# A change to a kernel

A Trainium2 kernel in raw Bass. Each change is traced through the code before it is run; then its result is given, and at the end why.

## The inputs

From the reference program:

~~~python
D_MODEL = 1024
BATCH = 1
SEQ = 256
DEPTH = 2
HEAD_DIM = 64
SCALE = HEAD_DIM ** -0.5
ROPE_THETA = 10000.0
NORM_EPS = 1e-5
BAND = 128
A_HEADS = 8
A_KV_HEADS = 2
A_GROUP = A_HEADS // A_KV_HEADS
CMP_BLOCK = 32
CMP_STRIDE = 16
CMP_HIDDEN = 256
SEL_BLOCK = 64
SEL_TOPK = 16
NSA_WINDOW = 512
NSA_QBLOCK = 64
N_BRANCH = 3
B_HEADS = 8
B_KV_HEADS = 2
B_GROUP = B_HEADS // B_KV_HEADS
B_WINDOW = 128
C_HEADS = 16
C_PATTERNS = ((128, 1), (512, 4), (2048, 16))
A_Q = A_HEADS * HEAD_DIM
A_KV = A_KV_HEADS * HEAD_DIM
A_GATES = A_HEADS * N_BRANCH
B_Q = B_HEADS * HEAD_DIM
B_KV = B_KV_HEADS * HEAD_DIM
EVEN_IN = A_Q + 6 * A_KV + A_GATES + B_Q + 2 * B_KV
EVEN_MIX = A_Q + B_Q
ODD_IN = 3 * C_HEADS * HEAD_DIM
ODD_MIX = C_HEADS * HEAD_DIM
FFN_HIDDEN = -(-8 * D_MODEL // (3 * 256)) * 256
N_EVEN = (DEPTH + 1) // 2
N_ODD = DEPTH // 2
D_HEAD = 64
GRID_W = 64
Q_BLOCK = 128
RMS_EPS = 1e-6
H_A = D_MODEL // (2 * D_HEAD)
WIN_R = 8
WIN_C = 16
H_B = D_MODEL // (2 * D_HEAD)
def setup_inputs(seed=0):
    out = dict(first_inputs(seed))
    for name, value in second_inputs(seed + 1).items():
        if name != "x":
            out[name + "_2"] = value
    return out
def setup_inputs(seed=0):
    import zlib
    import numpy as np
    out = dict(_drawn_inputs(seed))
    spreads = {}
    factors = {'attn_norm': 4.511,
     'final_norm': 2.747,
     'cmp_pe_k': 8.0,
     'cmp_pe_v': 7.512,
     'sinks': 6.771,
     'gq_a_2': 6.423,
     'gk_a_2': 6.609,
     'rpb_a_2': 3.394,
     'gq_b_2': 8.0,
     'gk_b_2': 8.0,
     'g_cq_2': 8.0,
     'g_ckv_2': 5.942,
     'gq_c_2': 8.0,
     'gk_c_2': 8.0,
     'gq_d_2': 13.576,
     'lam_q1_2': 36.768,
     'lam_k1_2': 64.0,
     'lam_q2_2': 2.699,
     'lam_k2_2': 37.957,
     'gk_d_2': 4.001,
     'g_sub_d_2': 8.0}
    for name, (base, spread) in spreads.items():
        noise = np.random.default_rng([zlib.crc32(name.encode()), seed]).standard_normal(out[name].shape)
        drawn = base * np.exp(spread * noise) if base else spread * noise
        out[name] = __import__('jax').numpy.asarray(drawn.astype(out[name].dtype))
    for name, factor in factors.items():
        out[name] = (out[name] * factor).astype(out[name].dtype)
    return out
~~~

## The kernel

This version passes the check below. Parts that the changes do not touch are left out, as marked.

~~~python
import numpy as np
import concourse.bass as bass
from concourse import mybir
from contextlib import ExitStack
F32 = mybir.dt.float32
F32R = mybir.dt.float32r
BF16 = mybir.dt.bfloat16
ALU = mybir.AluOpType
ACT = mybir.ActivationFunctionType
AX = mybir.AxisListType
P = 128
T = 256
NT = T // P
D = 1024
KT = D // P
HD = 64
SCALE = HD ** -0.5
FFN = 2816
FT = FFN // P
NEG = -1.0e30
EPS_1, EPS_2 = 1e-5, 1e-6
MLA_D = 96
LAM_INIT = 0.8 - 0.6 * float(np.exp(-0.3))
CMP = T // 16 - 1
UNIT = 1024
RING = 8
AHEAD = 4
def cut(lo, hi):
    return [(a, min(512, hi - a)) for a in range(lo, hi, 512)]
COLS = {
# ... lines 31 to 41 left out
    def chunk(name, c, tiles, width):
        per = max(k for k in (1, 2, 4, 8) if k * width <= UNIT and tiles % k == 0)
        for k in range(0, tiles, per):
            out.append((name, c, k, per, width))
    def projection(name, which=None):
        tok, feat = COLS[name]
        for c, (_, w) in enumerate(tok + feat):
            if which is None or c in which:
                chunk(name, c, KT, w)
    def ffn(layer):
        for c in range(FT // 2):
            chunk(f"gu{layer}", c, KT, 512)
        for c in range(FT):
            chunk(f"down{layer}", c, 1, D)
# ... lines 56 to 71 left out
UNITS = stream()
FIRST, LAST = {}, {}
# ... lines 74 to 88 left out
NORM_HI = {"norm0": 0, "norm1": 4, "norm2": 8, "norm3": 12, "norm5": 16, "norm6": 20}
STAGES = ("attn0", "attn1", "attn2", "attn3")
INST0 = {"attn0": 0, "attn1": 24, "attn2": 40, "attn3": 56}
PAIR0 = {"attn0": 0, "attn1": 8, "attn2": 16, "attn3": 24}
LAG = 2
TAIL = 4
# ... lines 95 to 99 left out
TABLE_COLS = _c
# ... lines 101 to 106 left out
GAIN_COLS = _c
def net(nc, a, out):
    ctx = ExitStack()
    sems = {}
    def sem(name):
        if name not in sems:
            sems[name] = ctx.enter_context(nc.semaphore(name))
        return sems[name]
    BASE = 16896
    cursor = [BASE]
    def place(name, shape, dtype=F32, at=None):
        size = 2 if dtype == BF16 else 4
        for n in shape[1:]:
            size *= n
        where = cursor[0] if at is None else at
        t = nc.alloc_sbuf_tensor_at(name, shape, dtype, offset=where)
        if at is None:
            cursor[0] = where + (size + 31) // 32 * 32
        return t
# ... lines 126 to 132 left out
    table = place("table", [P, TABLE_COLS])
    gains = place("gains", [P, GAIN_COLS])
# ... lines 135 to 140 left out
    w2 = place("w2", [P, 2, 192])
    pe_sb = place("pe_sb", [P, 2, 16])
    gsub = place("gsub", [P, 1])
# ... lines 144 to 149 left out
    hA = place("hA", [P, NT, D])
# ... lines 151 to 165 left out
    ps = ctx.enter_context(nc.psum_tensor("ps", [P, 8, 512], F32))
    TB, OB, SUM = 4, 6, 3
    OF = (SUM, 0)
    tab = lambda n: table[:, TAB[n][0]:TAB[n][0] + TAB[n][1]]
    ident = tab("ident")
    rt = lambda n, w: tab(n).rearrange("p (t s d) -> p t s d", t=NT, s=2, d=w)
    rope, rope_q, rope_ax = rt("rope", HD), rt("rope_q", HD), rt("rope_ax", HD)
# ... lines 173 to 178 left out
    z0, z1, z2, z3 = zw(2072), zw(3072), zw(2304), zw(1952)
    gT = z[:, 4608:6656].rearrange("p (k t) -> p k t", k=KT)
    heads = lambda ap, w=HD: ap.rearrange("p t (h d) -> p t h d", d=w)
# ... lines 182 to 240 left out
    LANDED = []
    for n in range(len(UNITS)):
        LANDED.append((LANDED[n - RING] if n >= RING else 0) + 16 * len(unit_parts(n)))
    def halves(n):
        _, _, _, ks, w = UNITS[n]
        return tuple(t[:, n % RING, 0:ks * w].rearrange("p (k n) -> p k n", k=ks) for t in (w_hi, w_lo))
    PREP = {
# ... lines 248 to 256 left out
    BLOCK = {s: {key: n for n, key in enumerate(blocks)} for s, blocks in PREP.items()}
    def source(kind, i, t):
        if kind in ("cmp", "ks", "kw", "bk"):
            h = {"cmp": 0, "ks": 4, "kw": 6, "bk": 8}[kind] + i
            return extra[:, t * 1280 + h * P:t * 1280 + (h + 1) * P]
        if kind == "kb":
            return extra[:, 3072 + (t * 2 + i) * P:3072 + (t * 2 + i + 1) * P]
        w, buf, lo = {"qp": (P, z0, 0), "qr": (P, hA, 0), "bq": (P, z0, 1304), "q": (P, z1, 0), "k": (P, z1, 1024),
                      "qa": (P, z2, 0), "ka": (P, z2, 512), "qb": (P, z2, 1536), "qd": (P, z3, 416),
                      "kd": (P, z3, 928), "qc": (MLA_D, lo_q, 0), "kc": (MLA_D, hA, 0)}[kind]
        return buf[:, t, lo + i * w:lo + (i + 1) * w]
    def pair_row(stage, kind, h):
        lo = HD * (h % 2)
        return reg[lo:lo + HD, BLOCK[stage][kind, h // 2], :]
    def dup_row(stage, kind, h, like):
        lo = HD * (like % 2)
        return reg[lo:lo + HD, BLOCK[stage][kind, h], :]
    def mask_passes(m):
        return lambda t: [(ident_b[:, :], mask_b[:, m, P * t:P * t + P * (t + 1)])]
    def count_passes(t):
        return [(ident_r[:, :], logc[:, part, P * t:P * t + P * (t + 1)]) for part in range(2)]
    def bias_passes(h):
        def f(t):
            row = bias_na[:, h, 2 - 2 * t, 63:64]
            return [(ident, bass.AP(row.tensor, row.offset, [row.ap[0], [64, 4], [-1, 64]]))]
        return f
    def instances(stage):
        out = []
        if stage == "attn0":
            for h in range(8):
                for br, (kk, vlo) in enumerate((("ks", 896), ("kw", 1152))):
                    out.append(dict(q=pair_row("prep0", "qr", h), k=dup_row("prep0", kk, h // 4, h),
                                    bias=mask_passes(0), v=(z0, vlo + HD * (h // 4), HD), causal=True, half=h % 2,
                                    pair=h // 2, first=False, last=br == 1, gate=(h, br + 1)))
            for h in range(8):
                out.append(dict(q=pair_row("prep0", "bq", h), k=dup_row("prep0", "bk", h // 4, h),
                                bias=mask_passes(1), v=(z0, 1944 + HD * (h // 4), HD), causal=True, half=h % 2,
                                pair=4 + h // 2, first=True, last=True, sink=h))
        if stage == "attn1":
# ... lines 296 to 318 left out
    INST = {s: instances(s) for s in STAGES}
# ... lines 320 to 323 left out
    def inst_pair(stage, e):
        return PAIR0[stage] + INST[stage][e]["pair"]
    def gated(stage, e):
        return stage == "attn2" or stage == "attn3" and e >= 8
    def prods(stage, p):
        return p - PAIR0["attn2"] + 1 if stage == "attn2" else 8 + p - PAIR0["attn3"] - 3
    def lows(p):
        return p + 1 if p < 24 else p - 3
    def mix_tile(stage, p):
        k = p - PAIR0[stage]
        return k if stage != "attn3" else (k + 4) % 8
    def bank_taken(p):
        if p < 16:
            return mix_lo, lows(p)
        if 24 <= p < 28:
            return mix_hi, p + 1
        return mix_prod, prods("attn2" if p < 24 else "attn3", p)
    def column(kt, t, causal):
        if causal:
            return {(0, 0): 0, (0, 1): P, (1, 1): 2 * P}[kt, t]
        return kt * T + t * P
    def next_units(stage):
        return FIRST[{"attn0": "w_out_e", "attn1": "w_out_o", "attn2": "w_out_e_2", "attn3": "w_out_o_2"}[stage], 0]
    POOL_UNITS = [(next_units("attn0"), next_units("attn0") + RING)]
    POOL_UNITS += [(next_units(st) + AHEAD, next_units(st) + RING) for st in STAGES[1:]]
    NORM_G = [("attn_norm", 0), ("ffn_norm", 0), ("attn_norm", 1), ("ffn_norm", 1), ("final_norm", 0),
              ("norm_e_2", 0), ("norm_o_2", 0)]
    def norm_dst(stage):
        def f(buf, k):
            t, k4 = k // 2, 4 * (k % 2)
            return buf[:, k4:k4 + 4, t * P:(t + 1) * P]
        return f
# ... lines 356 to 372 left out
    def _(pool):
        g = nc.gpsimd
        chain = [0]
        def link(ins):
            chain[0] += 1
            ins.then_inc(sem("pool_chain"), 1)
            pool.wait_ge(sem("pool_chain"), chain[0])
        def power(name, o, i, n):
            pool.wait_ge(sem(name + "_ms"), 1)
            g.tensor_tensor(o, i, halfs[:, 0:n], ALU.pow).then_inc(sem(name + "_rstd"), 1)
        def split(n):
            lo, hi = POOL_UNITS[n]
            pool.wait_ge(lo_ready, lo)
            for u in range(lo, hi):
                pool.wait_ge(hi_ready, u + 1)
                size = UNITS[u][3] * UNITS[u][4]
                g.tensor_tensor(w_lo[:, u % RING, 0:size], w_raw[:, u % RING, 0:size],
                                w_hi[:, u % RING, 0:size].bitcast(F32), ALU.subtract).then_inc(lo_ready, 1)
        def norm_power(k):
            for t in range(NT):
                pool.wait_ge(sem(f"norm{k}_ms"), t + 1)
                g.tensor_tensor(rstd[:, t:t + 1], ms[:, t:t + 1], halfs[:, 0:1], ALU.pow)\
                 .then_inc(sem(f"norm{k}_rstd"), 1)
        link(g.memset(halfs, -0.5))
        norm_power(0)
        g.memset(extra[:, 2560:3072], 0.0).then_inc(sem("zeros"), 1)
        pool.wait_ge(t_filled, FILL["norm0"] + 4)
        g.memset(hA[:, :, 512:1024], 0.0).then_inc(sem("zeros"), 1)
        for t in range(NT):
            pool.wait_ge(acc_free[t], DENSE["w_in_e"] + 2)
            src = z0[:, t, 512:768].rearrange("p (h d) -> p h d", d=HD)
            for c in range(2):
                ins = g.tensor_copy(kd[:, t, 0:4, c, :], src)
        ins.then_inc(sem("cmp_dup"), 1)
        split(0)
        norm_power(1)
        norm_power(2)
        split(1)
        norm_power(3)
        for t in range(NT):
            for k in (4, 5):
                pool.wait_ge(sem(f"norm{k}_ms"), t + 1)
                g.tensor_tensor(rstd[:, t:t + 1], ms[:, t:t + 1], halfs[:, 0:1], ALU.pow)\
                 .then_inc(sem(f"norm{k}_rstd"), 1)
        rp = a["rpb_a_2"]
        n_bias = 0
        for half in range(2):
            for u in range(6):
                dr = u - 2 - half
                src = bass.AP(rp.tensor, rp.offset + (dr + 7) * 31 + 15 - 63, [[1, 64], [15 * 31, 8], [1, 64]])
                pool.dma_start(bias_na[64 * half:64 * half + 64, :, u, :], src).then_inc(sem("bias_in"), 16)
                n_bias += 16
        pool.wait_ge(sem("bias_in"), n_bias)
        def window(h):
            for half in range(2):
                part = bias_na[64 * half:64 * half + 64, h]
                lo = part[:, :, 16:64]
                link(g.affine_select(out=lo, in_=lo, compare_op=ALU.is_ge, fill=NEG, base=8 + 47,
                                     pattern=[[0, 6], [-1, 48]], channel_multiplier=-1))
                hi = part[:, :, 0:48]
                link(g.affine_select(out=hi, in_=hi, compare_op=ALU.is_ge, fill=NEG, base=7 - 63,
                                     pattern=[[0, 6], [1, 48]], channel_multiplier=1))
            pool.sem_inc(sem("bias_ready"), 1)
        power("qa", hrs[:, 0:16], hss[:, 0:16], 16)
        window(0)
# ... lines 438 to 450 left out
        split(3)
        pool.wait_ge(sem("gsub_ready"), 1)
        for t in range(NT):
            pool.wait_ge(acc_free[t], DENSE["gate_o"] + 4)
        gd = gT[:, 4:8, :].rearrange("p (f h) t -> p f (h t)", f=2)
        link(g.tensor_scalar(gd, gd, gsub[:, 0:1], None, ALU.mult))
        for hf in range(2):
            pool.wait_ge(mix_hi, PAIR0["attn3"] + 2 * hf + 2)
            if hf == 0:
                link(g.memset(ones, 1.0))
            link(g.tensor_tensor(od_sq[:, hf, :], odp[:, hf, :], odp[:, hf, :], ALU.mult))
            pool.sem_inc(sem("od_sq"), 1)
        pool.wait_ge(sem("od_ms"), 1)
        g.tensor_tensor(od_rstd, od_rstd, halfs[:, 0:8], ALU.pow).then_inc(sem("od_rstd"), 1)
        g.tensor_tensor(odp, odp, gd, ALU.mult).then_inc(sem("od_gated"), 1)
    @block.scalar
    def _(act):
        n = nc.scalar
        split_to = [0]
        def split(upto):
            for u in range(split_to[0], min(upto, len(UNITS))):
                act.wait_ge(slot_full[u % RING], LANDED[u])
                if u >= RING:
                    act.wait_ge(units_used, u - RING + 1)
                size = UNITS[u][3] * UNITS[u][4]
                n.activation(w_hi[:, u % RING, 0:size], w_raw[:, u % RING, 0:size], ACT.Copy).then_inc(hi_ready, 1)
            split_to[0] = max(split_to[0], min(upto, len(UNITS)))
        def load_gain(k, wait, dst=None):
            name, r = NORM_G[k]
            src = a[name][r:r + 1, :] if name != "final_norm" else a[name].rearrange("(o n) -> o n", o=1)
            if wait is not None:
                act.wait_ge(sem(f"norm{wait}_h"), 4)
            act.dma_start(gb[:, :] if dst is None else dst, src.partition_broadcast(P))\
               .then_inc(sem(f"gain{k}_in"), 16)
        def square(k, t, c, ready, count):
            act.wait_ge(ready, count)
            cols = slice(c * 512, c * 512 + 512)
            n.activation(hA[:, t, cols], x[:, t, cols], ACT.Square, scale=D ** -0.5,
                         accum_out=ss[:, 2 * t + c:2 * t + c + 1]).then_inc(sem(f"norm{k}_ss"), 1)
        def squares_out(name, k):
            for c in range(2):
                for t in range(NT):
                    square(k, t, c, acc_free[t], DENSE[name] + c + 1)
        def squares_down(layer, k):
            for t in range(NT):
                for c in range(2):
                    square(k, t, c, acc_free[t], DENSE[f"down{layer}"] + c + 1)
        def norm_high(stage):
            for k in range(4):
                f = FILL[stage] + k
                act.wait_ge(t_filled, f + 1)
                n.activation(norm_dst(stage)(hT_hi, k), ps[:, TB + f % 2, :].rearrange("p (b t) -> p b t", b=4),
                             ACT.Copy).then_inc(t_hi, 1)
        def drain(stage, fills):
            for k in fills:
                f = FILL[stage] + k
                if f % 2 == 0:
                    act.wait_ge(t_filled, f + 1)
                    rows = MLA_D if stage == "prep3" and k >= 4 else P
                    n.activation(reg[0:rows, 2 * k:2 * k + 2, :].rearrange("p b t -> p (b t)"),
                                 ps[0:rows, TB, :], ACT.Copy).then_inc(t_drained[0], 1)
        def take(name, c, dst, dense=None, done=None):
            d = DENSE[name] + c if dense is None else dense
            act.wait_ge(units_used, done)
            lo, w = dst[1:]
            n.activation(dst[0][:, 0, lo:lo + w], ps[:, 2 * (d % 2), 0:w], ACT.Copy).then_inc(acc_free[0], 1)
        def chunk(name, c, buf):
            done = LAST[name, c]
            split(done + AHEAD)
            take(name, c, (buf, *COLS[name][0][c]), done=done)
        def gate_chunks(name, which, dense):
            for g, c in enumerate(which):
                done = LAST[name, c]
                split(done + AHEAD)
                act.wait_ge(units_used, done)
                for b in range(4):
                    d = dense + 2 * g + b // 2
                    n.activation(gT[:, 4 * g + b, :], ps[:, 2 * (d % 2) + b % 2, 0:T], ACT.Silu)\
                     .then_inc(acc_free[b % 2], 1)
# ... lines 530 to 571 left out
                e = s - LAG - (3 if gated(stage, s - LAG - 3) else 2)
                if 0 <= e < len(inst) and inst[e]["ends"]:
                    mix_high(stage, e)
                if s >= 3 and s % 2:
                    split(base + min(RING, (0 if stage == "attn0" else AHEAD) + (s - 1) // 2))
                if stage == "attn3" and s in (18, 19):
                    hf = s - 18
                    act.wait_ge(sem("od_normed"), hf + 1)
                    n.activation(hT_hi[:, 4 + 2 * hf:6 + 2 * hf, :].rearrange("p h t -> p (h t)"), odp[:, hf, :],
                                 ACT.Copy).then_inc(sem("od_hi"), 1)
        def mix_high(stage, e):
            p = inst_pair(stage, e)
            if stage in ("attn0", "attn1"):
                act.wait_ge(pv_done, INST0[stage] + e + 1)
                src = ps[:, OB + p % 2, 0:T]
            elif stage == "attn3" and p - PAIR0[stage] < 4:
                k = p - PAIR0[stage]
                act.wait_ge(pv_done, INST0[stage] + e + 1)
                n.activation(od[:, k, :], ps[:, OB + p % 2, 0:T], ACT.Copy).then_inc(mix_hi, 1)
                return
            else:
                act.wait_ge(mix_prod, prods(stage, p))
                src = tmp[:, (p % 2) * T:(p % 2) * T + T]
            n.activation(hT_hi[:, mix_tile(stage, p), :], src, ACT.Copy).then_inc(mix_hi, 1)
        act.dma_start(table[:, :], a["tables"]).then_inc(sem("table_in"), 16)
        load_gain(0, None)
        act.dma_start(gains[:, :], a["gains"].partition_broadcast(P)).then_inc(sem("gains_in"), 16)
        for s, name in ((0, "cmp_k_w2"), (1, "cmp_k_w2"), (2, "cmp_v_w2")):
            act.dma_start(w2[:, :, s * 64:s * 64 + 64], a[name][0].rearrange("(f p) n -> p f n", p=P))\
               .then_inc(sem("small_in"), 16)
        act.dma_start(pe_sb[:, 0, :], a["cmp_pe_k"]).then_inc(sem("small_in"), 16)
        act.dma_start(pe_sb[:, 1, :], a["cmp_pe_v"]).then_inc(sem("small_in"), 16)
        act.dma_start(gsub[:, :], a["g_sub_d_2"].rearrange("o n -> n o")).then_inc(sem("small_in"), 16)
        for t in range(NT):
            for c in range(2):
                square(0, t, c, sem(f"x{t}_in"), 16)
        split(4)
        act.wait_ge(sem("table_in"), 16)
        n.activation(ident_b[:, :], ident, ACT.Copy)
        n.activation(ident_r[:, :], ident, ACT.Copy)
        n.activation(mask_b[:, :, :], masks[:, 0:2, :], ACT.Copy)
        n.activation(logc[:, 0, :], masks[:, 2, :], ACT.Copy).then_inc(sem("narrow"), 1)
        norm_high("norm0")
        load_gain(1, 0)
        chunk("w_in_e", 0, z0)
        chunk("w_in_e", 1, z0)
        drain("prep0", range(0, 4))
        chunk("w_in_e", 2, z0)
        drain("prep0", range(4, 7))
        act.wait_ge(acc_free[1], DENSE["w_in_e"] + 3)
        n.activation(small[:, 200:248].rearrange("p (t n) -> p t n", t=2), z0[:, :, 1280:1304], ACT.Exp, scale=-1.0)\
         .then_inc(sem("gate_exp"), 1)
        chunk("w_in_e", 3, z0)
        drain("prep0", range(7, 8))
        chunk("w_in_e", 4, z0)
        done = LAST["cmp_k_w1", 0]
        split(done + AHEAD)
        act.wait_ge(units_used, done)
        n.activation(h1[:, 0:256], ps[0:32, H1, 0:256], ACT.Silu).then_inc(sem("h1"), 1)
        done = LAST["cmp_v_w1", 0]
        split(done + AHEAD)
        act.wait_ge(units_used, done)
        n.activation(h1[:, 256:512], ps[0:32, H1 + 1, 0:256], ACT.Silu).then_inc(sem("h1"), 1)
        drain("prep0", range(8, 11))
        act.wait_ge(sem("cmp_shift"), 1)
        n.activation(cexp, cexp, ACT.Exp).then_inc(sem("cmp_exp"), 1)
        attention("attn0")
        def projection_out(name):
            for c in range(2):
                split(LAST[name, c] + AHEAD)
        projection_out("w_out_e")
        squares_out("w_out_e", 1)
        norm_high("norm1")
        load_gain(2, 1)
        ffn(0)
        squares_down(0, 2)
        norm_high("norm2")
        load_gain(3, 2)
        for c in range(6):
            chunk("w_qkv_o", c, z1)
# ... lines 652 to 655 left out
        squares_out("w_out_o", 3)
        norm_high("norm3")
        load_gain(5, 3)
        load_gain(4, 3, dst=gain_final)
        ffn(1)
        for t in range(NT):
            for c in range(2):
                square(4, t, c, acc_free[t], DENSE["down1"] + c + 1)
            for c in range(2):
                square(5, t, c, sem("norm4_h"), 2 * t + c + 1)
        norm_high("norm5")
        load_gain(6, 5)
        def squares(name, src, count):
            act.wait_ge(sem(name + "_in"), 1)
            n.activation(tmp_heads(src), src, ACT.Square).then_inc(sem(name + "_sq"), 1)
        chunk("w_in_e_2", 0, z2)
        squares("qa", heads(z2[:, :, 0:512]), 8)
        chunk("w_in_e_2", 1, z2)
        squares("ka", heads(z2[:, :, 512:1024]), 8)
        chunk("w_in_e_2", 2, z2)
        drain("prep2", range(0, 2))
        chunk("w_in_e_2", 3, z2)
        squares("qb", heads(z2[:, :, 1536:2048]), 8)
        drain("prep2", range(2, 4))
        chunk("w_in_e_2", 4, z2)
        squares("kb", heads(z2[:, :, 2048:2176]), 2)
        gate_chunks("w_in_e_2", (5, 6), DENSE["gate_e"])
        drain("prep2", range(4, 7))
        attention("attn2")
        projection_out("w_out_e_2")
        squares_out("w_out_e_2", 6)
        norm_high("norm6")
        chunk("w_in_o_2", 0, z3)
        chunk("w_in_o_2", 1, z3)
        squares("qd", heads(z3[:, :, 416:928]), 8)
        for k in range(2):
            f = FILL["lora"] + k
# ... lines 693 to 695 left out
        chunk("w_in_o_2", 2, z3)
        squares("kd", heads(z3[:, :, 928:1440]), 8)
        split(LAST["w_cq_b_2", 0] + AHEAD)
        act.wait_ge(units_used, LAST["w_cq_b_2", 0])
# ... lines 700 to 711 left out
        drain("prep3", range(0, 4))
        for name, src in (("qc", heads(lo_q, MLA_D)), ("kc", kcat)):
            act.wait_ge(sem(name + "_in"), 1)
            n.activation(tmp_heads(src), src, ACT.Square).then_inc(sem(name + "_sq"), 1)
# ... lines 716 to 720 left out
    def _(dve):
# ... lines 722 to 724 left out
        def link(ins):
            chain[0] += 1
            ins.then_inc(sem("dve_chain"), 1)
            dve.wait_ge(sem("dve_chain"), chain[0])
        def signal(ins, name, k=1):
            ins.then_inc(sem(name), 1)
            dve.wait_ge(sem(name), k)
        def split(upto):
            for lo, hi in POOL_UNITS:
                if split_to[0] == lo and upto > lo:
                    split_to[0] = hi
                    if upto > hi:
                        dve.wait_ge(lo_ready, hi)
            for u in range(split_to[0], min(upto, len(UNITS))):
                dve.wait_ge(hi_ready, u + 1)
                size = UNITS[u][3] * UNITS[u][4]
                v.tensor_tensor(w_lo[:, u % RING, 0:size], w_raw[:, u % RING, 0:size],
                                w_hi[:, u % RING, 0:size].bitcast(F32), ALU.subtract).then_inc(lo_ready, 1)
            split_to[0] = max(split_to[0], min(upto, len(UNITS)))
        def stats(k, t, eps, pieces):
            dve.wait_ge(sem(f"norm{k}_ss"), pieces)
            v.scalar_tensor_tensor(out=ms[:, t:t + 1], in0=ss[:, 2 * t:2 * t + 1], scalar=eps,
                                   in1=ss[:, 2 * t + 1:2 * t + 2], op0=ALU.add, op1=ALU.add)\
             .then_inc(sem(f"norm{k}_ms"), 1)
        def scale(k, t, q, dst=None, g=None):
            dve.wait_ge(sem(f"norm{k}_rstd"), t + 1)
            if t == 0 and q == 0:
                dve.wait_ge(sem(f"gain{k}_in"), 16)
            cols = slice(q * 512, q * 512 + 512)
            v.scalar_tensor_tensor(out=(hA if dst is None else dst)[:, t, cols], in0=x[:, t, cols],
                                   scalar=rstd[:, t:t + 1], in1=(gb if g is None else g)[:, cols],
                                   op0=ALU.mult, op1=ALU.mult).then_inc(sem(f"norm{k}_h"), 1)
        def low(stage, k):
            f = FILL[stage] + k
            dve.wait_ge(t_hi, NORM_HI[stage] + k + 1)
            dst = norm_dst(stage)
            v.tensor_tensor(dst(hT_lo, k), ps[:, TB + f % 2, :].rearrange("p (b t) -> p b t", b=4),
                            dst(hT_hi, k).bitcast(F32), ALU.subtract).then_inc(t_drained[f % 2], 1)
        def norm_first(k, eps, pieces):
            stats(k, 0, eps, pieces)
            scale(k, 0, 0)
            scale(k, 0, 1)
        def norm_second(k, eps):
            stage = f"norm{k}"
            stats(k, 1, eps, 4)
            low(stage, 0)
            scale(k, 1, 0)
            low(stage, 1)
            scale(k, 1, 1)
            low(stage, 2)
            low(stage, 3)
        def drain(stage, fills):
            for k in fills:
                f = FILL[stage] + k
                if f % 2:
                    dve.wait_ge(t_filled, f + 1)
                    rows = MLA_D if stage == "prep3" and k >= 4 else P
                    v.tensor_copy(reg[0:rows, 2 * k:2 * k + 2, :].rearrange("p b t -> p (b t)"),
                                  ps[0:rows, TB + 1, :]).then_inc(t_drained[1], 1)
        def wait_taken(name, count):
            for t in range(NT):
                dve.wait_ge(acc_free[t], DENSE[name] + count)
        def take(d, buf, lo, w, done):
            dve.wait_ge(units_used, done)
            v.tensor_copy(buf[:, 1, lo:lo + w], ps[:, 2 * (d % 2) + 1, 0:w]).then_inc(acc_free[1], 1)
        def chunk(name, c, buf):
            done = LAST[name, c]
            split(done + AHEAD)
            take(DENSE[name] + c, buf, *COLS[name][0][c], done)
            wait_taken(name, c + 1)
        def add(name, t, c):
            d = DENSE[name] + c
            cols = slice(c * 512, c * 512 + 512)
            v.tensor_tensor(x[:, t, cols], x[:, t, cols], ps[:, 2 * (d % 2) + t, :], ALU.add)\
             .then_inc(acc_free[t], 1)
        def added(name, t):
            dve.wait_ge(acc_free[t], DENSE[name] + 2)
        def add_down(layer, t):
            name = f"down{layer}"
            if t == 0:
                dve.wait_ge(sem("down_first"), layer + 1)
            else:
                dve.wait_ge(units_used, LAST[name, FT - 1])
            add(name, t, 0)
            add(name, t, 1)
            added(name, t)
        def rotate(src, dst_list, rt_, H, half):
            t_ = tm(H, 2 * half)
            cos, sin = rt_[:, :, 0, :], rt_[:, :, 1, :]
            sh = [P, NT, H, half]
            v.tensor_tensor(t_[:, :, :, 0:half], src[:, :, :, half:2 * half],
                            bc(sin[:, :, 0:half].unsqueeze(2), sh), ALU.mult)
            link(v.tensor_tensor(t_[:, :, :, half:2 * half], src[:, :, :, 0:half],
                                 bc(sin[:, :, half:2 * half].unsqueeze(2), sh), ALU.mult))
            first = dst_list[0]
            link(v.tensor_tensor(first, src, bc(cos.unsqueeze(2), [P, NT, H, 2 * half]), ALU.mult))
            for dst in reversed(dst_list):
                link(v.tensor_tensor(dst, first, t_, ALU.add))
# ... lines 823 to 886 left out
                link(v.tensor_tensor(fac[:, i, :], fac[:, i, :], gates[:, :, h, br], ALU.mult))
            if it.get("lam"):
                link(v.tensor_tensor(fac[:, i, :], fac[:, i, :], bc(lam[:, 2:3], [P, 2]), ALU.mult))
            w = P if it["causal"] else T
            v.tensor_scalar(prob[:, i % 3, 0:w], prob[:, i % 3, 0:w], fac[:, i, 0:1], None, ALU.mult)
            v.tensor_scalar(prob[:, i % 3, 256:512], prob[:, i % 3, 256:512], fac[:, i, 1:2], None, ALU.mult)\
             .then_inc(probs_ready, 1)
        def mix_product(stage, e):
            p = inst_pair(stage, e)
            dve.wait_ge(pv_done, INST0[stage] + e + 1)
            if prods(stage, p) > 2:
                dve.wait_ge(mix_lo, lows(p) - 2)
            v.tensor_tensor(tmp[:, (p % 2) * T:(p % 2) * T + T], ps[:, OB + p % 2, 0:T], gT[:, mix_tile(stage, p), :],
                            ALU.mult).then_inc(mix_prod, 1)
        def mix_low(stage, e):
            p = inst_pair(stage, e)
            if 24 <= p < 28:
                return
            src = tmp[:, (p % 2) * T:(p % 2) * T + T] if gated(stage, e) else ps[:, OB + p % 2, 0:T]
            dve.wait_ge(mix_hi, p + 1)
            k = mix_tile(stage, p)
            v.tensor_tensor(hT_lo[:, k, :], src, hT_hi[:, k, :].bitcast(F32), ALU.subtract).then_inc(mix_lo, 1)
        norm_first(0, EPS_1, 2)
        norm_second(0, EPS_1)
        split(4)
        dve.wait_ge(sem("narrow"), 1)
        link(v.tensor_tensor(logc[:, 1, :], masks[:, 2, :], logc[:, 0, :].bitcast(F32), ALU.subtract))
        chunk("w_in_e", 0, z0)
        rotate(heads(z0[:, :, 0:512]), [heads(hA[:, :, 0:512])], rope_q, 8, 32)
        dve.sem_inc(sem("q0_ready"), 1)
        chunk("w_in_e", 1, z0)
        rotate(heads(z0[:, :, 768:896]), [kd[:, :, 4:6, 0, :], kd[:, :, 4:6, 1, :]], rope, 2, 32)
        dve.sem_inc(sem("ks_ready"), 1)
        drain("prep0", range(0, 4))
        chunk("w_in_e", 2, z0)
        rotate(heads(z0[:, :, 1024:1152]), [kd[:, :, 6:8, 0, :], kd[:, :, 6:8, 1, :]], rope, 2, 32)
        dve.sem_inc(sem("kw_ready"), 1)
        drain("prep0", range(4, 7))
        dve.wait_ge(t_drained[0], (FILL["prep0"] + 6 + 1) // 2)
        dve.wait_ge(t_drained[1], (FILL["prep0"] + 6) // 2)
        dve.wait_ge(sem("small_in"), 96)
        bt32 = tmp[:, 0:1024].rearrange("p (s l n) -> p s l n", s=2, l=16)
        link(v.memset(tmp[:, 0:1024], 0.0))
        for s in range(2):
            for u in range(2):
                for l2 in range(2):
                    pr = slice(64 * l2, 64 * l2 + 64)
                    blk = reg[pr, BLOCK["prep0"]["cmp", 2 * s + u], :]
                    src = bass.AP(blk.tensor, blk.offset + l2, [blk.ap[0], [2, 16], [16, CMP]])
                    ins = v.tensor_tensor(bt32[pr, s, :, u * CMP:(u + 1) * CMP], src,
                                          bc(pe_sb[pr, s, :].unsqueeze(2), [64, 16, CMP]), ALU.add)
        link(ins)
        link(v.tensor_copy(bt_hi[:, :, :, :], bt32))
        signal(v.tensor_tensor(bt_lo[:, :, :, :], bt32, bt_hi[:, :, :, :].bitcast(F32), ALU.subtract), "blocks")
        chunk("w_in_e", 3, z0)
        rotate(heads(z0[:, :, 1304:1816]), [heads(z0[:, :, 1304:1816])], rope_q, 8, 32)
        rotate(heads(z0[:, :, 1816:1944]), [kd[:, :, 8:10, 0, :], kd[:, :, 8:10, 1, :]], rope, 2, 32)
        dve.sem_inc(sem("b_ready"), 1)
        drain("prep0", range(7, 8))
        chunk("w_in_e", 4, z0)
        link(v.tensor_scalar(nsink, sinks, -1.0, None, ALU.mult))
        dve.wait_ge(sem("gate_exp"), 1)
        link(v.tensor_scalar(small[:, 200:248], small[:, 200:248], 1.0, None, ALU.add))
        link(v.reciprocal(small[:, 200:248], small[:, 200:248]))
        split(LAST["cmp_v_w1", 0])
        drain("prep0", range(8, 11))
        dve.wait_ge(sem("h1_T"), 1)
        dve.wait_ge(sem("zeros"), 2)
        for f in range(2):
            ins = v.tensor_copy(h1k[:, f, :], ps[:, HT, 32 * f:32 * f + 2 * CMP])
        ins.then_inc(sem("h1k"), 1)
        for f in range(2):
            for u in range(2):
                lo = 64 + 32 * f + CMP * u
                ins = v.tensor_copy(h1v[:, f, u, :, 0:CMP], bc(ps[:, HT, lo:lo + CMP].unsqueeze(1), [P, 4, CMP]))
        ins.then_inc(sem("h1v"), 1)
        dve.wait_ge(sem("kc"), 1)
        v.tensor_scalar(kcT, ps[:, KC, 0:2 * CMP], SCALE, None, ALU.mult).then_inc(sem("kc_sb"), 1)
        dve.wait_ge(sem("vc"), 1)
        for u in range(2):
            for h in range(4):
                ins = v.tensor_copy(vbd[32 * h:32 * h + 32, u, 64 * h:64 * h + 64],
                                    ps[32 * h:32 * h + 32, VC, 64 * u:64 * u + 64])
        ins.then_inc(sem("vc_sb"), 1)
        dve.wait_ge(sem("cmp_scores"), 1)
# ... lines 972 to 1018 left out
        for c in range(6):
            chunk("w_qkv_o", c, z1)
            if c < 4:
                sec = heads(z1[:, :, 512 * c:512 * c + 512])
                rotate(sec, [sec], rope_q if c < 2 else rope, 8, 32)
                dve.sem_inc(sem("qk1_ready"), 1)
            if 1 <= c < 5:
                drain("prep1", range(2 * c - 2, 2 * c))
# ... lines 1027 to 1039 left out
        def head_stats(name, at, H, w, src):
            dve.sem_inc(sem(name + "_in"), 1)
            dve.wait_ge(sem(name + "_sq"), 1)
            sq = tmp_heads(src)
            link(v.tensor_reduce(out=hss[:, at:at + NT * H].rearrange("p (t h) -> p t h", t=NT), in_=sq, axis=AX.X,
                                 op=ALU.add))
            signal(v.tensor_scalar(hss[:, at:at + NT * H], hss[:, at:at + NT * H], 1.0 / w, EPS_2, ALU.mult, ALU.add),
                   name + "_ms")
        def head_scale(name, at, H, w, src, g=None):
            dve.wait_ge(sem(name + "_rstd"), 1)
            r_ = hrs[:, at:at + NT * H].rearrange("p (t h) -> p t h", t=NT)
            link(v.tensor_tensor(src, src, bc(r_.unsqueeze(3), [P, NT, H, w]), ALU.mult))
            if g is not None:
                for t in range(NT):
                    ins = v.tensor_tensor(src[:, t], src[:, t], bc(g.unsqueeze(1), [P, H, w]), ALU.mult)
                link(ins)
# ... lines 1056 to 1068 left out
        def rotate_axial(src, dst, c, s, H):
            cos, sin = gtab[:, :, c, :], gtab[:, :, s, :]
            t_ = tm(H).rearrange("p t h (b c) -> p t h b c", b=4)
            s_ = src.rearrange("p t h (b c) -> p t h b c", b=4)
            for b in range(4):
                ins = v.tensor_tensor(t_[:, :, :, b, :], s_[:, :, :, b ^ 1, :],
                                      bc(sin[:, :, 16 * b:16 * b + 16].unsqueeze(2), [P, NT, H, 16]), ALU.mult)
            link(ins)
            link(v.tensor_tensor(src, src, bc(cos.unsqueeze(2), [P, NT, H, HD]), ALU.mult))
            for d_ in dst:
                link(v.tensor_tensor(d_, src, tm(H), ALU.add))
        qa, ka = heads(z2[:, :, 0:512]), heads(z2[:, :, 512:1024])
        qb, kb = heads(z2[:, :, 1536:2048]), heads(z2[:, :, 2048:2176])
        chunk("w_in_e_2", 0, z2)
        head_stats("qa", 0, 8, HD, qa)
# ... lines 1084 to 1086 left out
        head_scale("qa", 0, 8, HD, qa, gain("gq_a_2"))
        dve.sem_inc(sem("qa_ready"), 1)
        chunk("w_in_e_2", 1, z2)
        head_stats("ka", 16, 8, HD, ka)
        split(LAST["w_in_e_2", 2] + AHEAD)
        head_scale("ka", 16, 8, HD, ka, gain("gk_a_2"))
        dve.sem_inc(sem("ka_ready"), 1)
        chunk("w_in_e_2", 2, z2)
        drain("prep2", range(0, 2))
# ... lines 1096 to 1209 left out
    def _(pe):
        m = nc.tensor
        def open_fill(f):
            if f >= 2:
                pe.wait_ge(t_drained[f % 2], f // 2)
        def drained(f):
            pe.wait_ge(t_drained[0], (f + 2) // 2)
            pe.wait_ge(t_drained[1], (f + 1) // 2)
        def transpose_blocks(stage, fills):
            for k in fills:
                f = FILL[stage] + k
                open_fill(f)
                for b, (kind, i) in enumerate(PREP[stage][2 * k:2 * k + 2]):
                    for t in range(NT):
                        src = source(kind, i, t)
                        ins = m.transpose(ps[0:src.shape[1], TB + f % 2, b * T + t * P:b * T + t * P + P], src, ident)
                ins.then_inc(t_filled, 1)
        def from_norm(k, stage):
            for t in range(NT):
                for q in range(2):
                    pe.wait_ge(sem(f"norm{k}_h"), 2 * t + q + 1)
                    f = FILL[stage] + 2 * t + q
                    open_fill(f)
                    for b in range(4):
                        kt = 4 * q + b
                        ins = m.transpose(ps[:, TB + f % 2, b * P:b * P + P], hA[:, t, kt * P:(kt + 1) * P], ident)
                    ins.then_inc(t_filled, 1)
            drained(FILL[stage] + 2)
            late[0] = FILL[stage] + 3
        late = [None]
        def tile_ready(kk):
            if kk >= 4 and late[0] is not None:
                drained(late[0])
                late[0] = None
        def product(o, lhs, rhs, start, stop):
            m.matmul(o, lhs[1], rhs[0], start=start, stop=False)
            m.matmul(o, lhs[0], rhs[0], start=False, stop=False)
            return m.matmul(o, lhs[0], rhs[1], start=False, stop=stop)
        def chunk(name, c, dense, lhs=(hT_hi, hT_lo), tiles=KT):
            for u in range(FIRST[name, c], LAST[name, c]):
                pe.wait_ge(lo_ready, u + 1)
                _, _, k0, ks, w = UNITS[u]
                tile_ready(k0 + ks - 1)
                wh, wl = halves(u)
                for t in range(NT):
                    if k0 == 0 and dense >= 2:
                        pe.wait_ge(acc_free[t], dense - 1)
                    for k in range(ks):
                        kk = k0 + k
                        l = tuple(b[:, kk, t * P:(t + 1) * P] for b in lhs)
                        ins = product(ps[:, 2 * (dense % 2) + t, 0:w], l, (wh[:, k, :], wl[:, k, :]),
                                      kk == 0, kk == tiles - 1)
                ins.then_inc(units_used, 1)
# ... lines 1263 to 1314 left out
            def down(j, t):
                u = FIRST[f"down{layer}", j]
                pe.wait_ge(lo_ready, u + 1)
                wh, wl = halves(u)
                for half in range(2):
                    cols = slice(half * 512, half * 512 + 512)
                    l = tuple(b[:, j, t * P:(t + 1) * P] for b in (hid_hi, hid_lo))
                    ins = product(ps[:, 2 * ((d + half) % 2) + t, :], l, (wh[:, 0, cols], wl[:, 0, cols]),
                                  j == 0, j == FT - 1)
                return ins
# ... lines 1325 to 1334 left out
        def attention(stage, at_step=None):
            inst, i0, f0 = INST[stage], INST0[stage], FILL[stage]
            for s in range(len(inst) + LAG + 1):
# ... lines 1338 to 1352 left out
                if 0 <= j < len(inst):
# ... lines 1354 to 1356 left out
                    for kt in range(NT):
                        for t in range(NT):
                            if not (causal and kt > t):
                                col = column(kt, t, causal)
                                ins = m.transpose(ps[:, TB + f % 2, col:col + P],
                                                  prob[:, i % 3, 256 * t + kt * P:256 * t + kt * P + P], ident)
                    ins.then_inc(t_filled, 1)
                j = s - LAG - 1
                if 0 <= j < len(inst):
                    i, f, it = i0 + j, f0 + j, inst[j]
                    p = inst_pair(stage, j)
                    buf, lo, w = it["v"]
                    rows = slice(64 * it["half"], 64 * it["half"] + w)
                    if it["opens"] and p >= 2:
                        pe.wait_ge(*bank_taken(p - 2))
                    if it["opens"] and stage == "attn0" and it["pair"] < 4:
                        q = it["pair"]
                        m.matmul(ps[:, OB + p % 2, 0:T], vbd[:, q // 2, P * (q % 2):P * (q % 2) + P],
                                 pcT[:, q // 2, :], start=True, stop=False, skip_group_check=True)
                    pe.wait_ge(t_drained[f % 2], f // 2 + 1)
                    o = ps[rows, OB + p % 2, 0:T]
                    m.matmul(o, buf[:, 0, lo:lo + w], probT[:, i % 2, 0:T], start=it["first"], stop=False,
                             skip_group_check=True)
                    if it["causal"]:
                        ins = m.matmul(ps[rows, OB + p % 2, P:T], buf[:, 1, lo:lo + w], probT[:, i % 2, T:T + P],
                                       start=False, stop=it["last"], skip_group_check=True)
                    else:
                        ins = m.matmul(o, buf[:, 1, lo:lo + w], probT[:, i % 2, T:2 * T], start=False,
                                       stop=it["last"], skip_group_check=True)
                    ins.then_inc(pv_done, 1)
                if at_step:
                    at_step(s)
        pe.wait_ge(sem("table_in"), 16)
        from_norm(0, "norm0")
        d = DENSE["w_in_e"]
        chunk("w_in_e", 0, d)
        chunk("w_in_e", 1, d + 1)
        pe.wait_ge(sem("q0_ready"), 1)
        transpose_blocks("prep0", range(0, 4))
        chunk("w_in_e", 2, d + 2)
        pe.wait_ge(sem("cmp_dup"), 1)
        pe.wait_ge(sem("ks_ready"), 1)
        transpose_blocks("prep0", range(4, 7))
        chunk("w_in_e", 3, d + 3)
        pe.wait_ge(sem("kw_ready"), 1)
        transpose_blocks("prep0", range(7, 8))
        chunk("w_in_e", 4, d + 4)
        pe.wait_ge(sem("blocks"), 1)
        for t in range(NT):
            pe.wait_ge(acc_free[t], d + 5)
        for s, name in enumerate(("cmp_k_w1", "cmp_v_w1")):
            for u in range(FIRST[name, 0], LAST[name, 0]):
                pe.wait_ge(lo_ready, u + 1)
                wh, wl = halves(u)
                for k in range(4):
                    l = UNITS[u][2] + k
                    ins = product(ps[0:32, H1 + s, 0:256], (bt_hi[:, s, l, :], bt_lo[:, s, l, :]),
# ... lines 1414 to 1418 left out
        for s in range(2):
            for f in range(2):
                lo = 32 * (2 * s + f)
                ins = m.transpose(ps[:, HT, lo:lo + 32], h1[:, 256 * s + P * f:256 * s + P * f + P], ident[0:32, 0:32])
        ins.then_inc(sem("h1_T"), 1)
        pe.wait_ge(sem("h1k"), 1)
        pe.wait_ge(sem("small_in"), 96)
        for f in range(2):
            ins = m.matmul(ps[:, KC, 0:2 * CMP], w2[:, f, 0:128], h1k[:, f, :], start=f == 0, stop=f == 1)
        ins.then_inc(sem("kc"), 1)
        pe.wait_ge(sem("h1v"), 1)
        for u in range(2):
            for f in range(2):
                ins = m.matmul(ps[:, VC, 64 * u:64 * u + 64], h1v[:, f, u, :, :].rearrange("p h c -> p (h c)"),
                               w2[:, f, 128:192], start=f == 0, stop=f == 1)
        ins.then_inc(sem("vc"), 1)
        drained(FILL["prep0"] + 10)
# ... lines 1436 to 1448 left out
        for u in range(2):
            for t in range(NT):
                ins = m.transpose(ps[:, TB + f % 2, (2 * u + t) * P:(2 * u + t + 1) * P],
                                  pcmp[:, u, t, :, :].rearrange("p h c -> p (h c)"), ident)
        ins.then_inc(t_filled, 1)
        drained(f)
# ... lines 1455 to 1517 left out
        for k in range(2):
            f = FILL["lora"] + k
            open_fill(f)
            for b in range(2):
                for t in range(NT):
                    c = min(2 * k + b, 2)
                    ins = m.transpose(ps[:, TB + f % 2, b * T + t * P:b * T + t * P + P],
                                      z3[:, t, c * P:(c + 1) * P], ident)
            ins.then_inc(t_filled, 1)
        chunk("w_in_o_2", 2, d + 2)
# ... lines 1528 to 1561 left out
def rotation(angles, signs, scale=1.0):
    t = np.stack([np.cos(angles), np.sin(angles) * signs], axis=1).astype(np.float32) * np.float32(scale)
    return t.reshape(NT, P, -1).transpose(1, 0, 2).reshape(P, -1)
def tables():
    f = np.float32
    pos = np.arange(T, dtype=f)
    def turned(p, dim, theta):
        inv = (1.0 / (f(theta) ** (np.arange(0, dim, 2, dtype=f) / f(dim)))).astype(f)
        a = (p[:, None] * inv[None, :]).astype(f)
        return np.concatenate([a, a], 1), np.concatenate([-np.ones(dim // 2, f), np.ones(dim // 2, f)])
# ... lines 1572 to 1592 left out
def kernel(**inputs):
# ... lines 1594 to 1602 left out
    aps = {name: nc.dram_tensor("in_" + name, v.shape, F32, kind="ExternalInput").ap() for name, v in arrays.items()}
    out = nc.dram_tensor("out_0", (1, T, D), F32, kind="ExternalOutput").ap()
# ... lines 1605 to 1608 left out
~~~

## The check

Each version is built for the chip and then run in the instruction-level simulator with its race detector on. The run must end, and the outputs must be finite and agree with the reference within bounds. A version can fail by a data race, a semaphore race, a deadlock, NaN or inf, wrong values, a read of memory that it has not written, or a refusal by the build. The simulator fills memory that was never written with NaN and refuses most reads of bytes that still belong to an earlier tile. The race detector takes semaphore waits and drains, with what follows from them, as order. Queue order serves between TensorE's matmuls and transposes, except in the row-tile case below; on another engine it does not order a compute instruction's write after an earlier compute instruction's read, whatever the distance. It also counts as data races, when nothing orders them, two engines on one PSUM bank and 32-partition quadrant, reads included; two matmuls from different row tiles of one tiling mode into one bank and quadrant; and two Pool instructions in which different Q7 cores both read or both write the same 16 partitions, the cores being counted from each operand's start partition. A wait on an engine's compute instruction covers its earlier compute instructions. Most reads of SBUF or PSUM bytes last written under another tensor's name are refused, padding included.

## Change 1, to the kernel above

~~~diff
--- before.py
+++ after.py
@@ -395,6 +395,13 @@
                  .then_inc(sem(f"norm{k}_rstd"), 1)
         link(g.memset(halfs, -0.5))
         norm_power(0)
+        for s, name in ((0, "cmp_k_w2"), (1, "cmp_k_w2"), (2, "cmp_v_w2")):
+            pool.dma_start(w2[:, :, s * 64:s * 64 + 64], a[name][0].rearrange("(f p) n -> p f n", p=P))\
+                .then_inc(sem("small_in"), 16)
+        pool.dma_start(pe_sb[:, 0, :], a["cmp_pe_k"]).then_inc(sem("small_in"), 16)
+        pool.dma_start(pe_sb[:, 1, :], a["cmp_pe_v"]).then_inc(sem("small_in"), 16)
+        pool.dma_start(gsub[:, :], a["g_sub_d_2"].rearrange("o n -> n o")).then_inc(sem("small_in"), 16)
+        pool.dma_start(gains[:, :], a["gains"].partition_broadcast(P)).then_inc(sem("gains_in"), 16)
         g.memset(extra[:, 2560:3072], 0.0).then_inc(sem("zeros"), 1)
         pool.wait_ge(t_filled, FILL["norm0"] + 4)
         g.memset(hA[:, :, 512:1024], 0.0).then_inc(sem("zeros"), 1)
@@ -593,27 +600,21 @@
                 act.wait_ge(mix_prod, prods(stage, p))
                 src = tmp[:, (p % 2) * T:(p % 2) * T + T]
             n.activation(hT_hi[:, mix_tile(stage, p), :], src, ACT.Copy).then_inc(mix_hi, 1)
-        act.dma_start(table[:, :], a["tables"]).then_inc(sem("table_in"), 16)
         load_gain(0, None)
-        act.dma_start(gains[:, :], a["gains"].partition_broadcast(P)).then_inc(sem("gains_in"), 16)
-        for s, name in ((0, "cmp_k_w2"), (1, "cmp_k_w2"), (2, "cmp_v_w2")):
-            act.dma_start(w2[:, :, s * 64:s * 64 + 64], a[name][0].rearrange("(f p) n -> p f n", p=P))\
-               .then_inc(sem("small_in"), 16)
-        act.dma_start(pe_sb[:, 0, :], a["cmp_pe_k"]).then_inc(sem("small_in"), 16)
-        act.dma_start(pe_sb[:, 1, :], a["cmp_pe_v"]).then_inc(sem("small_in"), 16)
-        act.dma_start(gsub[:, :], a["g_sub_d_2"].rearrange("o n -> n o")).then_inc(sem("small_in"), 16)
+        act.dma_start(ident, a["tables"][:, 0:P]).then_inc(sem("ident_in"), 16)
+        act.dma_start(table[:, P:], a["tables"][:, P:]).then_inc(sem("table_in"), 16)
         for t in range(NT):
             for c in range(2):
                 square(0, t, c, sem(f"x{t}_in"), 16)
-        split(4)
+        split(1)
+        norm_high("norm0")
+        load_gain(1, 0)
+        chunk("w_in_e", 0, z0)
         act.wait_ge(sem("table_in"), 16)
         n.activation(ident_b[:, :], ident, ACT.Copy)
         n.activation(ident_r[:, :], ident, ACT.Copy)
         n.activation(mask_b[:, :, :], masks[:, 0:2, :], ACT.Copy)
         n.activation(logc[:, 0, :], masks[:, 2, :], ACT.Copy).then_inc(sem("narrow"), 1)
-        norm_high("norm0")
-        load_gain(1, 0)
-        chunk("w_in_e", 0, z0)
         chunk("w_in_e", 1, z0)
         drain("prep0", range(0, 4))
         chunk("w_in_e", 2, z0)
@@ -908,12 +909,12 @@
             v.tensor_tensor(hT_lo[:, k, :], src, hT_hi[:, k, :].bitcast(F32), ALU.subtract).then_inc(mix_lo, 1)
         norm_first(0, EPS_1, 2)
         norm_second(0, EPS_1)
-        split(4)
+        chunk("w_in_e", 0, z0)
+        dve.wait_ge(sem("table_in"), 16)
+        rotate(heads(z0[:, :, 0:512]), [heads(hA[:, :, 0:512])], rope_q, 8, 32)
+        dve.sem_inc(sem("q0_ready"), 1)
         dve.wait_ge(sem("narrow"), 1)
         link(v.tensor_tensor(logc[:, 1, :], masks[:, 2, :], logc[:, 0, :].bitcast(F32), ALU.subtract))
-        chunk("w_in_e", 0, z0)
-        rotate(heads(z0[:, :, 0:512]), [heads(hA[:, :, 0:512])], rope_q, 8, 32)
-        dve.sem_inc(sem("q0_ready"), 1)
         chunk("w_in_e", 1, z0)
         rotate(heads(z0[:, :, 768:896]), [kd[:, :, 4:6, 0, :], kd[:, :, 4:6, 1, :]], rope, 2, 32)
         dve.sem_inc(sem("ks_ready"), 1)
@@ -1386,7 +1387,7 @@
                     ins.then_inc(pv_done, 1)
                 if at_step:
                     at_step(s)
-        pe.wait_ge(sem("table_in"), 16)
+        pe.wait_ge(sem("ident_in"), 16)
         from_norm(0, "norm0")
         d = DENSE["w_in_e"]
         chunk("w_in_e", 0, d)
~~~

### Trace

1. The hunks in order.
   - Pool body: six `small_in` DMAs (`w2`, `pe_sb`, `gsub`) and one `gains_in` DMA are added after `norm_power(0)`.
   - ACT prologue: those seven DMAs go away. The table DMA becomes `ident` (`ident_in`) plus `table[:, P:]` (`table_in`), both after `load_gain(0, None)`.
   - ACT body: `split(4)` becomes `split(1)`. `norm_high("norm0")`, `load_gain(1, 0)` and chunk 0 now precede the `table_in` wait and the four narrow copies.
   - DVE body: `split(4)` goes. Chunk 0, a new `table_in` wait, the q rotation and `q0_ready` now precede the `narrow` wait and the `logc` subtraction.
   - PE body: the first wait is on `ident_in` instead of `table_in`.

2. Table coverage. `ident` is `tab("ident")`, a P-wide column range of `table`. The two DMAs write `ident` from source columns 0..127 and table columns 128 to the end. They tile the table if `TAB["ident"]` starts at 0. The lines that fill `TAB` and most of `tables()` are left out, so the offset is not printed. Both halves keep the name `table`, and if the offset is 0 no byte is written twice. Nothing printed contradicts offset 0.

3. Does PE read `ident` before it lands? `pe.wait_ge(sem("ident_in"), 16)` precedes `from_norm(0, "norm0")`. One DMA increments that semaphore, by 16, and the Trainium skill's DMA page says the full 16 means all data landed. That read is ordered.

4. ACT reads `ident` in `n.activation(ident_b[:, :], ident, ACT.Copy)` after waiting only on `table_in`, which no longer covers columns 0..127. Is this a race with the `ident` DMA? Being issued on the same queue gives no order. However, `norm_high("norm0")` now stands earlier on ACT and waits `t_filled >= f + 1`. That increment comes from PE transposes issued after PE waited `ident_in >= 16`. The chain DMA, PE wait, transpose, `t_filled`, ACT closes it. `masks` lies elsewhere in the table and is covered by `table_in`.

5. DVE reads of the table. `rotate(... rope_q ...)` now runs before the `narrow` wait, which used to imply the table had landed. The added `dve.wait_ge(sem("table_in"), 16)` stands directly before it. Before that point DVE runs `norm_first`, `norm_second` and chunk 0, which read `x`, `rstd`, `gb`, `ss`, `hT_hi`, PSUM and weights. None of these is in the table. The subtraction reading `masks` and `logc[:, 0, :]` still follows `narrow`.

6. PE reads of narrowed operands. `ident_b` and `mask_b` are read in attention and are now written after ACT's take of chunk 0. Does PE have an order on them? For `w_in_e` chunk 3, PE waits `acc_free[0] >= dense - 1`; with dense starting at 0 that is 2. The second ACT increment is the take of chunk 1, issued after the narrow copies, and a wait on an engine's compute instruction covers its earlier compute instructions. Attention comes after this. `logc[:, 1, :]` is written by DVE before its chunk 1 take, which increments `acc_free[1]`, so the same chain holds. Any PE read of the remaining table is behind `q0_ready`, which DVE increments after its `table_in` wait.

7. Deadlock at the start. For width 512, `per` is 2, so chunk 0 has 4 units if its first column group is 512 wide. Then `LAST` is 4 and `done + AHEAD` is 8. ACT: `split(1)` raises `hi_ready` to 1, then `norm_high` k=0 waits fill 0. PE fills 0 and 1 without a drain wait. Fill 2 needs DVE `low(stage, 0)`, which needs `t_hi >= 1` from ACT, and that is available. Fill 3 needs `low(stage, 1)` and `norm0_h >= 4`. DVE issues scale(1,1) after low 1, so all four fills finish.
   - ACT `load_gain(1, 0)` waits `norm0_h >= 4`, already reached without any further ACT action.
   - ACT `split(8)` treats units 1..7, all below RING, so no `units_used` wait. DVE `split(8)` treats units 0..7, each behind `hi_ready >= u + 1`, raising `lo_ready` to 8. PE chunk 0 needs 4 and raises `units_used` to 4. Both takes then pass.
   - DVE next waits `table_in`, then later `narrow`. ACT reaches narrow after its own take, which does not depend on DVE's rotation. No cycle forms.

8. `hA` reuse. The rotation writes `hA[:, :, 0:512]`. PE's norm0 transposes read it earlier. DVE's take waits `units_used >= 4`, incremented by matmuls issued after those transposes. ACT's squares into `hA` precede DVE's scale through `norm0_ss` and `rstd`. The rotated source needs both halves of `z0`, and `wait_taken(name, 1)` waits both `acc_free` counters. PE's prep0 fills still wait `q0_ready`.

9. `gb` reuse. `load_gain(1, 0)` overwrites `gb` after `norm0_h >= 4`, meaning all four DVE scale reads are complete.

10. The DMAs on Pool. Six DMAs by 16 give 96; DVE and PE wait for exactly 96, so no partial total satisfies the wait. `gains_in` has one DMA. The transfers are fp32 to SBUF without transpose, legal for the Pool queue. `w2` needs 128 x 2 runs per DMA, the others about 128 runs; this is modest, and the placed tensors start at 16896, above the 16 KiB descriptor scratch. Pool issues them after `norm0_ms`, which needs ACT squares and DVE stats. Does a reader rely on the old earlier issue? The `pe_sb` and `w2` readers wait `small_in`. `gsub` is read on Pool after `gsub_ready`, whose lines are left out. `gains` readers are also partly left out, but the diff removes no wait on `gains_in`, and an earlier issue alone would not have ordered them.

11. Remaining semaphores. `dve_chain` counts follow program order on one engine, so moving the `logc` link below the rotation only renumbers them. `hi_ready` and `lo_ready` each keep a single incrementing engine here. One semaphore name is added.

12. Weighing. The riskiest new access is ACT's read of `ident` behind a wait on the DMA of the other columns. It closes through `act.wait_ge(t_filled, f + 1)` in `norm_high("norm0")`. The unprinted offset of `ident` and the left-out `gains` readers stay as small residual doubts. The forecast is a pass.

Verdict before the run: it passes the check (chance of passing: 88 in 100).

### Result

The version failed with a data race.

~~~text
RaceCondition: Single-core race (core 0)
READ(gains_56) without proper synchronization with prior op WRITE(gains_56) that updates gains_in to 16, but this READ only waited on gains_in >= 0. The prior op is SDMA packets on SWDGE queue 0 (qPoolDynamic) engines 0,1,2,3,4,5,6,7,8,9,10,11,12,13,14,15 (#6 on engine 0).
Prior Instruction I-725 :  PL DMACopy out=[dt.float32@gains_56_set:[[1224, 128], [1, 1224]]] in=[dt.float32@in_gains_set:[[0, 128], [1, 1224]]] queue=qPoolDynamic mode=Copy oob_is_err=True cce_op=AluOpType.bypass single_packet=False ant_dge_precooked=False  update:S[gains_in]+=16
Current Instruction I-2880 : DVE TensorScalarPtr wait:S[acc_free_1]>=5 out=[dt.float32@small_62_set+592:[[736, 128], [1, 8]]] in=[dt.float32@gains_56_set+960:[[1224, 128], [1, 8]], -1] op0=AluOpType.mult reverse0=False op1=AluOpType.bypass reverse1=False apply_transpose=False is_tensor_scalar_addr=False is_scalar_tensor_tensor=False is_tensor_tensor_scan=False negate_second_output=False  update:S[dve_chain]++1
~~~

## Trying a fix

The message sets DVE's `nsink` multiply (8 columns of `gains`, factor -1, after `acc_free_1>=5`) against the Pool DMA that raises `gains_in` to 16; DVE has waited for 0 of it. Before the change, ACT issued the `gains` DMA ahead of the six `small_in` DMAs. The Trainium skill's DMA page says a semaphore increment lands after every earlier write of its engine, so DVE's wait for `small_in` 96 also covered `gains`. Change 1 appends `pool.dma_start(gains[:, :], ...)` behind those six, so 96 says nothing of its data. Step 10 missed this implied order. A repair must order DVE's first printed read after `gains_in` 16. Reissuing `gains` first on Pool would also serve, but an explicit wait depends on no issue order and covers later DVE reads.

~~~diff
--- before.py
+++ after.py
@@ -946,4 +946,5 @@
         drain("prep0", range(7, 8))
         chunk("w_in_e", 4, z0)
+        dve.wait_ge(sem("gains_in"), 16)
         link(v.tensor_scalar(nsink, sinks, -1.0, None, ALU.mult))
         dve.wait_ge(sem("gate_exp"), 1)
~~~

The only `gains` DMA adds 16, so the new wait is reached exactly when its data has landed, and every later DVE read follows it. Pool issues that DMA after `norm0_ms`, long before it needs anything from this DVE point, so no cycle forms. No memory or semaphore is added. The remaining risk is a second lost order among left-out readers of `gains` or `gsub` on another engine; most likely those follow DVE signals raised after this wait. Chance of passing: 88 in 100.

The patched version passed the check.

The pass confirms that this wait removes the reported race and that no other fault shows in the check; the patched version was not run on a chip. It cures the fault and keeps the whole change, giving up no printed overlap except that DVE may stand at this point until `gains` lands. Issuing `gains` before the six `small_in` DMAs on Pool, the other place named, was not run. The forecast's "most likely those follow DVE signals" is a guess at left-out readers.

## Why change 1 failed

The deciding rule is in the Trainium skill's DMA page: the semaphore increment of an SDMA engine lands only after every earlier write from that SDMA engine, and says nothing of a DMA issued after it. Before the change that order on the ACT queue protected the `nsink` line, since the `gains` DMA and the six `small_in` DMAs each have 128 as the slowest dimension of both sides, which gives k = 16, so all of them run on the same 16 engines.

On a chip nothing orders the read either, so a late DMA would give wrong sink values. The long gap before the read makes that unlikely (not run), but the hazard is real.

The trace in hindsight. Step 10 went wrong. It said `gains` readers "are also partly left out, but the diff removes no wait on `gains_in`, and an earlier issue alone would not have ordered them". The printed `nsink` line reads `sinks`, whose definition is left out and which the message places in `gains`, and it was never traced to a wait. Comparing the order of the DMAs in the removed block with that in the first hunk, and asking which wait covers `nsink`, would have shown the loss.

Step 4 is too quick where it says that being issued on the same queue "gives no order". That holds here for queue position alone, but a wait for the full increment of a later DMA on the same queue and engines also covers the earlier one's writes.

Step 12 repeated the doubt of step 10 as small and residual instead of following it.

Step 11 is loose as well: `lo_ready` is incremented by DVE and, in Pool's `split`, by Pool. They are kept apart by `pool.wait_ge(lo_ready, lo)` and `dve.wait_ge(lo_ready, hi)`. Only the claim about the prologue holds, where DVE alone increments it.

To carry over. When DMAs are moved or reordered across queues, find for each destination the wait that covers its first reader on each engine. If that wait is on another DMA's semaphore, check that the moved DMA still precedes that one on the same queue and engines; where it does not, the reader needs another order, such as a wait on the moved DMA's own semaphore.
